# A change to a kernel

A Trainium2 kernel in Tile for eight cores. Each change is traced through the code before it is run; then its result is given, and at the end why.

## The inputs

From the reference program:

~~~python
D_MODEL = 1024
BATCH = 1
SEQ = 1024
DEPTH = 1
N_META = 16
BLOCK = 128
HEAD_DIM = 64
ROPE_THETA = 10000.0
EPS = 1e-6
NEG_INF = -1e30
SA_HEADS = 8
SA_KV_HEADS = 1
TOPK_MAX = 256
IDX_HEADS = 4
IDX_DIM = 64
SW_HEADS = 8
SW_KV_HEADS = 2
WINDOW = 128
D_FF = 2816
IN_SIZES = (
    SA_HEADS * HEAD_DIM,
    SA_KV_HEADS * HEAD_DIM,
    SA_KV_HEADS * HEAD_DIM,
    IDX_HEADS * IDX_DIM,
    IDX_DIM,
    IDX_HEADS,
    SW_HEADS * HEAD_DIM,
    SW_KV_HEADS * HEAD_DIM,
    SW_KV_HEADS * HEAD_DIM,
    D_MODEL,
    D_MODEL,
)
IN_WIDTH = int(sum(IN_SIZES))
IN_SPLITS = tuple(int(v) for v in np.cumsum(IN_SIZES)[:-1])
kernel_name = "hybrid_dsa_swa_sink_macaron_meta"
_drawn_inputs = setup_float32
def setup_float32(seed: int = 0) -> dict:
    key = jax.random.key(0)
    ks = jax.random.split(key, 20)
    f32 = jnp.float32
    nrm = lambda k, shape, fan_in: jax.random.normal(k, shape, f32) * (fan_in ** -0.5)
    gain = lambda k, shape: 1.0 + 0.01 * jax.random.normal(k, shape, f32)
    L = DEPTH
    return {
        "x": jax.random.normal(ks[0], (BATCH, SEQ, D_MODEL), f32),
        "meta_tokens": jax.random.normal(ks[1], (N_META, D_MODEL), f32),
        "norm_ffn1": gain(ks[2], (L, D_MODEL)),
        "w_ffn1_gate": nrm(ks[3], (L, D_MODEL, D_FF), D_MODEL),
        "w_ffn1_up": nrm(ks[4], (L, D_MODEL, D_FF), D_MODEL),
        "w_ffn1_down": nrm(ks[5], (L, D_FF, D_MODEL), D_FF),
        "norm_mix": gain(ks[6], (L, D_MODEL)),
        "w_in": nrm(ks[7], (L, D_MODEL, IN_WIDTH), D_MODEL),
        "sinks": 0.5 * jax.random.normal(ks[8], (L, SW_HEADS), f32),
        "w_branch_sparse": nrm(ks[9], (L, SA_HEADS * HEAD_DIM, D_MODEL), SA_HEADS * HEAD_DIM),
        "w_branch_swa": nrm(ks[10], (L, SW_HEADS * HEAD_DIM, D_MODEL), SW_HEADS * HEAD_DIM),
        "w_out": nrm(ks[11], (L, D_MODEL, D_MODEL), D_MODEL),
        "norm_ffn2": gain(ks[12], (L, D_MODEL)),
        "w_ffn2_gate": nrm(ks[13], (L, D_MODEL, D_FF), D_MODEL),
        "w_ffn2_up": nrm(ks[14], (L, D_MODEL, D_FF), D_MODEL),
        "w_ffn2_down": nrm(ks[15], (L, D_FF, D_MODEL), D_FF),
        "norm_final": gain(ks[16], (D_MODEL,)),
    }
def setup_float32(seed=0):
    import zlib
    import numpy as np
    out = dict(_drawn_inputs(seed))
    spreads = {}
    factors = {'norm_ffn1': 8.0, 'norm_mix': 8.0, 'sinks': 8.0, 'norm_ffn2': 8.0, 'norm_final': 5.712}
    for name, (base, spread) in spreads.items():
        noise = np.random.default_rng([zlib.crc32(name.encode()), seed]).standard_normal(out[name].shape)
        drawn = base * np.exp(spread * noise) if base else spread * noise
        out[name] = __import__('jax').numpy.asarray(drawn.astype(out[name].dtype))
    for name, factor in factors.items():
        out[name] = (out[name] * factor).astype(out[name].dtype)
    return out
def setup_inputs():
    return {k: jnp.asarray(v).astype(jnp.bfloat16) for k, v in setup_float32(0).items()}
~~~

## The kernel

This version passes the check below. Parts that the changes do not touch are left out, as marked.

~~~python
import ml_dtypes
import numpy as np
from concourse import mybir
import concourse.bass as bass
from concourse.kernels.custom_comms.operand import DstId, remote_transfer
from concourse.libnrt import PhysicalAddress, get_dma_mask_from_physical, logical_to_physical_core_id
BF = mybir.dt.bfloat16
F16 = mybir.dt.float16
F32 = mybir.dt.float32
AF = mybir.ActivationFunctionType
OP = mybir.AluOpType
AX = mybir.AxisListType
NK = 1040
DFF = 2816
ASC = 1.0 / 16.0
TINY = 1e-30
NTER = 8
NH = 11
def input_shard_spec():
    return {
        "w_ffn1_gate": (None, None, "hbm"),
        "w_ffn1_up": (None, None, "hbm"),
        "w_ffn1_down": (None, "hbm", None),
    }
# ... lines 25 to 55 left out
def kernel(tc, ins, outs):
# ... lines 57 to 59 left out
        def __init__(self, engine):
            self.engine = engine
        def __getattr__(self, name):
            call = getattr(self.engine, name)
            def run(*args, **kw):
                return tc.keep_in_program_order(call(*args, **kw))
            return run
    V, A, G, PE, SP = (InOrder(e) for e in (nc.vector, nc.scalar, nc.gpsimd, nc.tensor, nc.sync))
    GROUPS = [list(range(8))]
    tab_np, kpos_np, swm_np, rt_np = _tables()
    NT = tab_np.shape[-1]
# ... lines 71 to 85 left out
    BIG = {"act1", "swp", "gates", "mb"}
    with bigp as bigp, pool as pool, tpool as tpool, t4 as t4, t2 as t2, wpool as wpool, pp as pp, pp2 as pp2:
        def bank(shape, dt=F32, name="bk"):
            return pp.tile(shape, dt, name=name, tag="bk")
        def bank2(dt=F32, name="bk2"):
            return pp2.tile([128, 2, 512 if dt == F32 else 1024], dt, name=name, tag="bk2")
        def wtile(shape, name):
            return wpool.tile(shape, BF, name=name, tag="w")
        def C(shape, dt, name):
            if name in T4:
                return t4.tile(shape, dt, name=name, tag="t4")
            if name in BIG:
                return bigp.tile(shape, dt, name=name, tag="bg")
            if name in T2:
                return t2.tile(shape, dt, name=name, tag="t2")
            return pool.tile(shape, dt, name=name)
        idbf = C([128, 128], BF, "idbf")
        gr = C([24, 128], BF, "gr")
        A.dma_start(out=idbf[:], in_=t_idbf[:, :])
        A.dma_start(out=gr[0:8, :], in_=ins["norm_ffn1"][0].rearrange("(k p) -> k p", p=128))
# ... lines 106 to 121 left out
        def w_cols(src, c0, n, name):
            t = wtile([128, 8, 256], name)
            SP.dma_start(out=t[:, :, 0:n], in_=src[:, c0 : c0 + n].rearrange("(k p) c -> p k c", p=128))
            return t
        def w_rows(src, r0, name, nb=2):
            t = wtile([128, 2, 1024], name)
            SP.dma_start(out=t[:, 0:nb, :], in_=src[r0 : r0 + 128 * nb, :].rearrange("(b p) c -> p b c", p=128))
            return t
# ... lines 130 to 136 left out
        def late_consts():
            SP.dma_start(out=tabs[:], in_=t_tab[bass.ds(pid * 130, 128), :])
            SP.dma_start(out=kpos[:], in_=t_kpos[:, :].broadcast_to([128, NK]))
            SP.dma_start(out=tabT[:].rearrange("p a f -> p (a f)"), in_=t_rt[bass.ds(pid * 128, 128), :])
            SP.dma_start(out=swm[:], in_=t_swm[bass.ds(pid * 128, 128), :])
            SP.dma_start(out=sink8[:], in_=ins["sinks"][:, :].broadcast_to([128, 8]))
            SP.dma_start(out=gfin[:], in_=ins["norm_final"][:].unsqueeze(0).broadcast_to([128, 1024]))
            G.tensor_copy(id32[:], idbf[:])
# ... lines 145 to 149 left out
        def heat(n, src, w=128):
            ps = bank([128, w], name="heat")
            for i in range(n):
                PE.matmul(ps[:], lhsT=ones_bf[:], rhs=src[:, 0:w], start=True, stop=True)
        tick = C([128, 32], BF, "tick")
        ticks = []
        def mark(src):
            i = len(ticks)
            ticks.append(i)
            V.tensor_copy(tick[:, i : i + 1], src)
        def heat_marked(n):
            i = len(ticks) - 1
            ps = bank([128, 512], name="heat")
            for _ in range(n):
                PE.matmul(ps[:], lhsT=ones_bf[:], rhs=tick[:, i : i + 1].broadcast_to([128, 512]), start=True, stop=True)
        def heat_wide(n):
            ps = bank([128, 512], name="heat")
            for _ in range(n):
                PE.matmul(ps[:].rearrange("p (a b) -> p a b", a=4), lhsT=ones_bf[:], rhs=idbf[:].unsqueeze(1).broadcast_to([128, 4, 128]), start=True, stop=True)
# ... lines 169 to 181 left out
        def rsq(n, P):
            A.activation(sss[n][:], sss[n][:], AF.Abs_reciprocal_sqrt, scale=1.0 / 1024.0, bias=eps[0:P, :])
# ... lines 184 to 218 left out
        CH = [(256 * c, 2) for c in range(5)] + [(1280, 1)]
        cb, cb2 = C([128, NK], F32, "cb"), C([128, NK], F32, "cb2")
        for ci, (c0, nb) in enumerate(CH):
            g_t = w_cols(ins["w_ffn1_gate"][0], c0, 128 * nb, f"f1g{ci}")
            u_t = w_cols(ins["w_ffn1_up"][0], c0, 128 * nb, f"f1u{ci}")
            for b in range(nb):
                gu = bank2()
                for s_, wt in enumerate((g_t, u_t)):
                    for k in range(8):
                        PE.matmul(gu[:, s_, 0:260], lhsT=wt[:, k, 128 * b : 128 * b + 128], rhs=u1[:, k, :], start=(k == 0), stop=(k == 7))
                sg = tpool.tile([128, 260], F32, name="sg")
                A.activation(sg[:], gu[:, 0, 0:260], AF.Silu)
# ... lines 231 to 238 left out
            if ci == 2:
                V.tensor_tensor_reduce(sm8[:], sink8[:], tabs[:, 257 + 8 + NTER : 265 + 8 + NTER], 1.0, 0.0, OP.mult, OP.add, accum_out=sinkp[:])
                V.tensor_scalar(cnt0[:], tabs[:, 256:257], 1.0, 256.0, OP.add, OP.max)
        wd1 = [w_rows(ins["w_ffn1_down"][0], c0, f"f1d{ci}", nb) for ci, (c0, nb) in enumerate(CH)]
        def w_in_cols(c0, name, n=256, after=None):
            wt = wtile([128, 8, 256], name)
            if after is not None:
                G.tensor_copy(wt[0:1, 0, 0:1], after)
            SP.dma_start(out=wt[:, :, 0:n], in_=wi_[:, c0 : c0 + n].rearrange("(k p) c -> p k c", p=128))
            return wt
        wk = wtile([128, 8, 256], "wk")
        for c0, at, n in ((512, 0, 64), (896, 64, 68), (576, 132, 64)):
# ... lines 251 to 260 left out
        def down1(ps, d, c0):
            for f in range(NH):
                PE.matmul(ps, lhsT=wd1[f // 2][:, f % 2, 128 * d : 128 * d + 128], rhs=act1[:, f, c0 : c0 + 130], start=(f == 0), stop=(f == NH - 1))
# ... lines 264 to 267 left out
        h1 = C([128, 8, 130], F32, "h1")
        sq = C([128, 8, 130], BF, "sq")
        with tc.collective(replica_groups=GROUPS, shared_outs=[recv[:], pz[:]], sems=2) as cc:
            s0, s1 = cc.sems
# ... lines 272 to 291 left out
        def norm_T(hT, gi, n, name, finish, tail):
            hg = C([128, 8, n], F32, "hg_" + name)
            rr = C([128, n], F32, "rr_" + name)
            gk = lambda k: gT[:, 8 * gi + k : 8 * gi + k + 1]
            for t in range(4):
                finish(t)
                A.activation(sq[:, 2 * t : 2 * t + 2, 0:n], hT[:, 2 * t : 2 * t + 2, 0:n], AF.Square)
                for k in (2 * t, 2 * t + 1):
                    G.tensor_scalar(hg[:, k, :], hT[:, k, 0:n], gk(k), 1.0, OP.mult, OP.mult)
            rb = bank([128, n])
            for e in range(8):
                PE.matmul(rb[:], lhsT=ones_bf[:], rhs=sq[:, e, 0:n], start=(e == 0), stop=(e == 7))
            tail()
            A.activation(rr[:], rb[:], AF.Abs_reciprocal_sqrt, bias=eps[:])
            u = C([128, 8, n], F16, name)
            for k0, k1 in ((0, 4), (4, 6)):
                V.tensor_tensor(u[:, k0:k1, :], hg[:, k0:k1, :], rr[:].unsqueeze(1).broadcast_to([128, k1 - k0, n]), OP.mult)
            for k in (6, 7):
                G.tensor_tensor(u[:, k, :], hg[:, k, :], rr[:], OP.mult)
            return u
        A.activation(warm[:], eps[:], AF.Abs_reciprocal_sqrt)
        own = {}
        def own_down(t):
            own[t] = ps = bank2()
            for i in range(2):
                down1(ps[:, i, 0:130], 2 * t + i, 0)
        own_down(0)
        own_down(1)
        def add_peer(hf):
            s_ = slice(4 * hf, 4 * hf + 4)
            V.scalar_tensor_tensor(hx[:, s_, 0:128], recv[:, s_, 2:130], 0.5 / ASC, xT[:, s_, 0:128], OP.mult, OP.add)
            V.scalar_tensor_tensor(hx[:, s_, 128:130], recv[:, s_, 0:2], 0.5 / ASC, xT[:, s_, 128:130], OP.mult, OP.add)
# ... lines 324 to 327 left out
        def fin1(t):
            V.scalar_tensor_tensor(h1[:, 2 * t : 2 * t + 2, :], own[t][:, :, 0:130], 0.5 / ASC, hx[:, 2 * t : 2 * t + 2, :], OP.mult, OP.add)
            if t < 2:
                own_down(t + 2)
            if t == 1:
                add_peer(1)
        u2 = norm_T(h1, 1, 130, "u2", fin1, lambda: heat(10, idbf))
        A.activation(warm[:], eps[:], AF.Tanh)
        def rope_apply(E, src, tab, H, tag):
            t1 = tpool.tile([128, H, 64], F32, name="rt1_" + tag, tag="rt1", bufs=1)
            t2_ = tpool.tile([128, H, 64], F32, name="rt2_" + tag, tag="rt2", bufs=1)
            E.tensor_tensor(t1[:], src, tab[:, 0:64].unsqueeze(1).broadcast_to([128, H, 64]), OP.mult)
            E.tensor_tensor(t2_[:, :, 0:32], src[:, :, 32:64], tab[:, 64:96].unsqueeze(1).broadcast_to([128, H, 32]), OP.mult)
            E.tensor_tensor(t2_[:, :, 32:64], src[:, :, 0:32], tab[:, 96:128].unsqueeze(1).broadcast_to([128, H, 32]), OP.mult)
            return t1, t2_
        vrow, vmet = C([128, 192], F16, "vrow"), C([2, 192], F16, "vmet")
        wiv = C([128, 4], F32, "wiv")
        kown = [C([128, 130], F16, f"kown{s_}") for s_ in range(2)]
        def kproj(ps, c0, c1, rhs):
            for k in range(8):
                PE.matmul(ps, lhsT=u2[:, k, c0:c1], rhs=rhs(k), start=(k == 0), stop=(k == 7))
        def keys_mm(s_):
            held = []
            for wt, at in (((wk, w2)[s_], 0), (wks, 128 * s_)):
                ps = bank([128, 130])
                for k in range(8):
                    PE.matmul(ps[:], lhsT=wt[:, k, at : at + 128], rhs=u2[:, k, :], start=(k == 0), stop=(k == 7))
                held.append(ps)
            return held
        def keys_rope(s_, held):
            kt = [tpool.tile([128, 130], F32, name=f"kt{i}", tag=f"kt{i}", bufs=1) for i in range(2)]
            for i in range(2):
                V.tensor_tensor(kt[i][:], held[i][:], tabT[:, i, :], OP.mult)
            V.tensor_tensor(kown[s_][:], kt[0][:], kt[1][:], OP.add)
        def vals_mm(c0, c1):
            ps = bank([128, 196])
            kproj(ps[0 : c1 - c0, 0:68], c0, c1, lambda k: wk[:, k, 128:196])
            kproj(ps[0 : c1 - c0, 68:196], c0, c1, lambda k: w2[:, k, 128:256])
            return ps
        qir = C([128, 4, 64], F16, "qir")
        qiT = C([128, 4, 128], F16, "qiT")
        hk = keys_mm(0)
        keys_rope(0, hk)
        pq = bank2()
        kproj(pq[:, 0, 0:256], 0, 128, lambda k: wqi[:, k, :])
        hk = keys_mm(1)
        t1, t2_ = rope_apply(V, pq[:, 0, 0:256].rearrange("p (h d) -> p h d", h=4), tabs, 4, "qi")
        V.tensor_tensor(qir[:], t1[:], t2_[:], OP.add)
        keys_rope(1, hk)
        heat(4, idbf)
        pqt = bank([128, 4, 128], F16)
        for h in range(4):
            PE.transpose(pqt[64:128, h, :], qir[:, h, :], id16[:])
# ... lines 381 to 384 left out
        KT = [C([128, 8, 130], F16, f"KT{s_}") for s_ in range(2)]
        VT = C([128, 8, 192], F16, "VT")
        VM = C([16, 192], F16, "VM")
        with tc.collective(replica_groups=GROUPS, shared_outs=[KT[0][:], KT[1][:], VT[:]], sems=3) as cc:
            i0, i1 = (cc.remote_dma_broadcast_einops(KT[s_][:], kown[s_][:], remote_sem=cc.sems[s_], repeat="R p f -> S p R f") for s_ in range(2))
            i2 = cc.remote_dma_broadcast_einops(VT[:], vrow[:], remote_sem=cc.sems[2], repeat="R (j i) f -> S (R i) j f", sizes={"j": 8})
            cc.wait_inc(cc.sems[0], i0, acquire=[KT[0][:]])
            cc.wait_inc(cc.sems[1], i1, acquire=[KT[1][:]])
            cc.wait_inc(cc.sems[2], i2, acquire=[VT[:]])
        kaT = C([128, NK], F16, "kaT")
        ksT = C([128, NK], F16, "ksT")
        def by_block(s_, p0, p1):
            return KT[s_][p0:p1, :, 0:128].rearrange("p c (b i) -> p b c i", b=8)
        def by_meta(s_, p0, p1):
            return KT[s_][p0:p1, :, 128:130]
        def order(E, dst, p0, p1, s_):
            E.tensor_copy(dst[p0:p1, 16:NK].rearrange("p (b c i) -> p b c i", b=8, c=8), by_block(s_, p0, p1))
            E.tensor_copy(dst[p0:p1, 0:16].rearrange("p (c i) -> p c i", c=8), by_meta(s_, p0, p1))
        vv, vvm = C([128, 8, 65], F16, "vv"), C([16, 65], F16, "vvm")
        G.memset(vv[:, :, 64:65], 1.0)
        G.memset(vvm[:, 64:65], 1.0)
        G.memset(kaT[64:128, :], 0.0)
        G.memset(kaT[64:65, :], -1.0)
        wg.append(w_in_cols(1732 + 256, "gw1", after=KT[1][0:1, 0, 0:1]))
        wg += [w_in_cols(1732 + 256 * t, f"gw{t}") for t in range(2, 8)]
        wbw = [w_rows(ins["w_branch_swa"][0], 256 * t, f"wbw{t}") for t in range(2)]
        wbs = [w_rows(ins["w_branch_sparse"][0], 256 * t, f"wbs{t}") for t in range(2)]
        wo = [w_rows(ins["w_out"][0], 256 * t, f"wo{t}") for t in range(4)]
        order(G, ksT, 0, 128, 1)
        order(G, kaT, 0, 64, 0)
        held = {}
        def q_proj(i, ws, t):
            if t == 0:
                held["q", i] = bank([128, 512])
            kproj(held["q", i][:, 256 * t : 256 * t + 256], 0, 128, lambda k: ws[t][:, k, :])
        S = C([128, NK], F32, "S")
        relm = C([128, 4, 16], F32, "relm")
        psm = bank([128, 4, 16])
        for hh in range(4):
            PE.matmul(psm[:, hh, :], lhsT=qiT[64:128, hh, :], rhs=by_meta(0, 64, 128), start=True, stop=True, skip_group_check=True)
        A.activation(relm[:], psm[:], AF.Relu)
        for h in range(4):
            rel = t4.tile([128, 1024], F32, name="rel", tag="t4")
            ps = bank2()
            for c in range(2):
                PE.matmul(ps[:, c, :], lhsT=qiT[64:128, h, :], rhs=by_block(0, 64, 128)[:, 4 * c : 4 * c + 4], start=True, stop=True)
            if h == 0:
                for hh in range(4):
                    V.scalar_tensor_tensor(S[:, 0:16], relm[:, hh, :], wiv[:, hh : hh + 1], cb[:, 0:16] if hh == 0 else S[:, 0:16], OP.mult, OP.add)
            A.activation(rel[:].rearrange("p (c f) -> p c f", c=2), ps[:], AF.Relu)
            V.scalar_tensor_tensor(S[:, 16:NK], rel[:], wiv[:, h : h + 1], cb[:, 16:NK] if h == 0 else S[:, 16:NK], OP.mult, OP.add)
            if h == 1:
                pvm = vals_mm(128, 130)
# ... lines 438 to 441 left out
            if h == 3:
                q_proj(1, wqa, 0)
                q_proj(1, wqa, 1)
        with tc.collective(replica_groups=GROUPS, shared_outs=[VM[:]], sems=1) as cc:
            i3 = cc.remote_dma_broadcast_einops(VM[:], vmet[:], remote_sem=cc.sems[0], repeat="R i f -> S (R i) f")
            cc.wait_inc(cc.sems[0], i3, acquire=[VM[:]])
        qsb = C([128, 2, 512], F32, "qsb")
        qsr = C([128, 4, 2, 64], F16, "qsr")
        qar = C([128, 8, 64], F16, "qar")
        qsT = C([128, 8, 4, 16], F16, "qsT")
        qaT = C([128, 8, 128], F16, "qaT")
        G.memset(qaT[64:128], 0.0)
        gates = C([128, 16, 128], F16, "gates")
        swp = C([128, 8, 256], F16, "swp")
        owT = C([128, 4, 128], F16, "owT")
        wmx, wneg, wsum, wsk, wr = (C([128, 8], F32, "w" + s) for s in ("mx", "neg", "sum", "sk", "r"))
        dg = C([128, 8, 128], F16, "dg")
        tab8 = tabs[:, 128:256]
        def q_rope(i):
            src = qsb[:, i, :].rearrange("p (h d) -> p h d", h=8)
            t1, t2_ = rope_apply(G, src, tab8, 8, "q8")
            if i == 0:
                for v in range(2):
                    G.tensor_tensor(qsr[:].rearrange("p g v d -> p v g d")[:, v], t1[:, 4 * v : 4 * v + 4, :], t2_[:, 4 * v : 4 * v + 4, :], OP.add)
            else:
                G.tensor_tensor(qar[:], t1[:], t2_[:], OP.add)
        def qs_mm():
            held["pst"] = pst = bank([128, 4, 128], F16)
            for g in range(4):
                PE.transpose(pst[:, g, :], qsr[:, g, :, :], id16[:])
        def qs_cp():
            A.copy(qsT[:].rearrange("p j g i -> p g j i"), held["pst"][:].rearrange("p g (j i) -> p g j i", j=8))
        def qa_mm():
            held["pat"] = pat = bank([64, 8, 128], F16)
            for h in range(8):
                PE.transpose(pat[:, h, :], qar[:, h, :], id16[:])
        def qa_cp():
            A.copy(qaT[0:64], held["pat"][:])
        def sw_qk(t_):
            held[t_] = ps = bank2()
            for jj in range(4):
                j = 4 * t_ + jj
                o = ps[:, jj // 2, 256 * (jj % 2) : 256 * (jj % 2) + 256]
                k0 = 0 if j == 0 else 16 + 128 * (j - 1)
                kn = 144 if j == 0 else 256
                for v in range(2):
                    PE.matmul(
                        o[64 * v : 64 * v + 64, 0:kn], lhsT=qsT[64 * v : 64 * v + 64, j], rhs=ksT[64 * v : 64 * v + 64, k0 : k0 + kn],
                        start=(jj % 2 == 0), stop=False, skip_group_check=True,
                    )
                PE.matmul(o, lhsT=idbf[:], rhs=swm[:, 256:512] if j == 0 else swm[:, 0:256], start=False, stop=(jj % 2 == 1), skip_group_check=True)
        def sw_max(t_):
            V.tensor_reduce(wmx[:, 4 * t_ : 4 * t_ + 4], held[t_][:].rearrange("p b (j k) -> p (b j) k", j=2), AX.X, OP.max)
        def sw_neg():
            G.tensor_scalar(wneg[:], wmx[:], sinkp[:], -1.0, OP.max, OP.mult)
            G.tensor_scalar(wsk[:], wneg[:], sinkp[:], None, OP.add)
        def sw_exp(j0, j1):
            for j in range(j0, j1):
                o = held[j // 4][:, (j % 4) // 2, 256 * (j % 2) : 256 * (j % 2) + 256]
                A.activation(swp[:, j, :], o, AF.Exp, bias=wneg[:, j : j + 1], accum_out=wsum[:, j : j + 1])
        def sw_sum():
            G.tensor_tensor(wr[:], wsk[:], wsum[:], OP.add)
        def sw_norm():
            V.reciprocal(wr[:], wr[:])
            for j in range(8):
                if j % 2 == 0:
                    A.activation(dg[:, j, :], id16[:], AF.Copy, scale=wr[:, j : j + 1])
                else:
                    G.tensor_scalar(dg[:, j, :], id16[:], wr[:, j : j + 1], 1.0, OP.mult, OP.mult)
        def sw_pv(j):
            if j == 0:
                held["o"] = bank([128, 512])
            if j % 2 == 0:
                held["pt"] = bank([128, 2, 256], name="pt")
                PE.matmul(held["pt"][:].rearrange("p a (b c) -> p (a b) c", b=2), lhsT=ones_bf[:], rhs=idbf[:].unsqueeze(1).broadcast_to([128, 4, 128]), start=True, stop=True)
            pt = held["pt"][:, j % 2, :]
            for kb in range(2):
                k0 = 128 * kb if j else 16 * kb
                PE.matmul(pt[:, 128 * kb : 128 * kb + 128], lhsT=swp[:, j, k0 : k0 + 128], rhs=dg[:, j, :], start=True, stop=True, skip_group_check=True)
            if j % 2:
                pts = tpool.tile([128, 2, 256], F16, name="pts", bufs=3)
# ... lines 523 to 525 left out
        def sw_pv2(j):
            pow_, pts = held["o"], held["pts", j]
            for v in range(2):
                for h2_ in range(2):
                    for kb in range(2):
                        kn = 16 if (j == 0 and kb == 0) else 128
                        vsrc = VM[:, 64 + 64 * v : 128 + 64 * v] if kn == 16 else VT[:, j - 1 + kb, 64 + 64 * v : 128 + 64 * v]
                        rhs = pts[0:kn, kb, 64 * v : 64 * v + 64].rearrange("p (a e i) -> p e a i", a=2, e=2)[:, h2_]
                        PE.matmul(
                            pow_[64 * h2_ : 64 * h2_ + 64, :].rearrange("p (a q) -> p a q", a=4)[:, 2 * v : 2 * v + 2, 16 * j : 16 * j + 16],
                            lhsT=vsrc, rhs=rhs, start=(kb == 0), stop=(kb == 1), skip_group_check=True,
                        )
        def gate_mm(t):
            held["g", t] = ps = bank([128, 2, 128])
            for b in range(2):
                for k in range(8):
                    PE.matmul(ps[:, b, :], lhsT=wg[t][:, k, 128 * b : 128 * b + 128], rhs=u2[:, k, 0:128], start=(k == 0), stop=(k == 7))
        def gate(t):
            A.activation(gates[:, 2 * t : 2 * t + 2, :], held["g", t][:], AF.Tanh, scale=0.5)
        sm = {}
        def s1_(name, w=1):
            if name not in sm:
                sm[name] = C([128, w], F32, "sm_" + name)
            return sm[name]
        junk = C([128, NK], BF, "junk")
        junkA = C([128, NK], BF, "junkA")
        rmax, rmin, c1, c2 = s1_("rmax"), s1_("rmin"), s1_("c1"), s1_("c2")
        A.copy(qsb[:, 0, :], held["q", 0][:])
        q_rope(0)
        G.tensor_copy(vv[:, :, 0:64], VT[:, :, 0:64])
        G.tensor_copy(vvm[:, 0:64], VM[:, 0:64])
        for t in range(2):
            gate_mm(t)
        A.activation(junkA[:], S[:], AF.Sign, bias=npiv[:, 0:1], accum_out=c1[:])
        A.activation(junkA[:], S[:], AF.Sign, bias=npiv[:, 1:2], accum_out=c2[:])
        junk32 = C([128, NK], F32, "junk32")
        V.tensor_tensor_reduce(junk32[:], S[:], cb2[:], 1.0, 3e38, OP.add, OP.min, accum_out=rmin[:])
        V.tensor_reduce(rmax[:], S[:], AX.X, OP.max)
        A.copy(qsb[:, 1, :], held["q", 1][:])
        q_rope(1)
        gate(0)
        gate(1)
        g1, g2, n2, ta, tb, lob, hib, ca = (s1_(x) for x in ("g1", "g2", "n2", "ta", "tb", "lob", "hib", "ca"))
        CT = 512.0 - NK
        V.tensor_scalar(g1[:], c1[:], CT, None, OP.is_ge)
        V.tensor_scalar(g2[:], c2[:], CT, None, OP.is_ge)
# ... lines 572 to 578 left out
        NTS = 2 * NTER + 1
# ... lines 580 to 587 left out
        def first_count():
            G.tensor_scalar(c1[:], c1[:], 0.5, 0.5 * NK, OP.mult, OP.add)
            G.tensor_scalar(c2[:], c2[:], 0.5, 0.5 * NK, OP.mult, OP.add)
            G.tensor_tensor(ca[:], c2[:], cnt0[:], OP.subtract)
            G.tensor_scalar(cnt0[:], ca[:], g2[:], cnt0[:], OP.mult, OP.add)
            G.tensor_tensor(ca[:], c1[:], cnt0[:], OP.subtract)
            G.tensor_scalar(cnts[:, 0:1], ca[:], g1[:], cnt0[:], OP.mult, OP.add)
        first_count()
        beside = [
            lambda: (gate_mm(2), qs_mm(), gate_mm(3), gate(2)),
            lambda: (qs_cp(), gate(3), sw_qk(0), qa_mm(), sw_qk(1)),
            lambda: (sw_max(0), gate_mm(4)),
            lambda: (qa_cp(), gate(4), sw_max(1), sw_neg(), gate_mm(5), gate_mm(6)),
            lambda: (sw_exp(0, 2), gate(5), gate_mm(7)),
            lambda: (sw_exp(2, 5),),
            lambda: (sw_exp(5, 8), A.activation(wsk[:], wsk[:], AF.Exp), sw_sum()),
            lambda: (sw_norm(), gate(6), gate(7)),
        ]
        for k in range(NTER):
# ... lines 607 to 609 left out
            if k == 0:
                L = ts[:, 0:1]
            elif k < NTER - 1:
                V.scalar_tensor_tensor(Ls[:, k : k + 1], uA[:], L, uB[:], OP.add, OP.add)
                L = Ls[:, k : k + 1]
# ... lines 615 to 625 left out
            if k == 0:
                heat_marked(3)
        psx = bank([128, 8, 16])
        for h in range(8):
            PE.matmul(psx[:, h, :], lhsT=qaT[:, h, :], rhs=kaT[:, 0:16], start=(h == 0), stop=False, skip_group_check=True)
        idb = idbf[:].unsqueeze(1)
        mx, mxm = C([128, 8], F32, "mx"), C([128, 8], F32, "mxm")
        maug = C([128, 8], F16, "maug")
        qks = {}
        def qk(h, masked=False):
            qks[h] = ps = bank2()
            for c in range(2):
                PE.matmul(ps[:, c, :], lhsT=qaT[:, h, :], rhs=kaT[:, 16 + 512 * c : 528 + 512 * c], start=True, stop=not masked, skip_group_check=masked)
        def qk_mask(h):
            for c in range(2):
                PE.matmul(qks[h][:, c, :], lhsT=idbf[:], rhs=selb[:, 16 + 512 * c : 528 + 512 * c], start=False, stop=True, skip_group_check=True)
        def rowmax(h):
            V.tensor_tensor_reduce(
                junk[:, 0:1024], qks.pop(h)[:].rearrange("p c f -> p (c f)"), selb[:, 16:NK], 1.0, -3e38, OP.add, OP.max,
                accum_out=mx[:, h : h + 1],
            )
        def max_copy(h):
            A.copy(junkA[:, 0:1024].rearrange("p (c f) -> p c f", c=2), qks.pop(h)[:])
        def max_copied(h):
            V.tensor_scalar(junk[:, 0:1024], junkA[:, 0:1024], 0.0, None, OP.add, OP.max, accum_out=mx[:, h : h + 1])
        qk(0)
        qk(1, True)
        def sw_values():
            for j in (0, 1, 2, 3, 4, 5):
                sw_pv(j)
            for j in (0, 1):
                sw_pv2(j)
            for j in (6, 7):
                sw_pv(j)
            for j in (2, 3, 4, 5):
                sw_pv2(j)
        def sw_last():
            sw_pv2(6)
            sw_pv2(7)
            A.copy(owT[:], held["o"][:].rearrange("p (a q) -> p a q", a=4))
            for hf in range(2):
                G.tensor_scalar(gates[:, 8 + 4 * hf : 12 + 4 * hf, :], gates[:, 8 + 4 * hf : 12 + 4 * hf, :], 1.0, 1.0, OP.add, OP.mult)
        lm, cm, cnt = s1_("lm", NTS), s1_("cm", NTS), s1_("cnt")
        V.tensor_scalar(cnts[:, 1:NTS].rearrange("p (k t) -> p k t", t=2)[:, :, 1], sbs[:], -0.5, 0.5 * NK, OP.mult, OP.add)
        V.tensor_scalar(lm[:], cnts[:], 256.0, -2e30, OP.is_lt, OP.mult)
        V.tensor_tensor_reduce(cm[:], lm[:], ts[:], 1.0, -3e38, OP.add, OP.max, accum_out=lo[:])
        V.tensor_scalar(lm[:], cnts[:], 256.0, 1e6, OP.is_lt, OP.mult)
        V.tensor_scalar(junk32[:], S[:], lo[:], -2e30, OP.is_lt, OP.mult)
        V.tensor_tensor_reduce(cm[:], lm[:], cnts[:], 1.0, 3e38, OP.add, OP.min, accum_out=cnt[:])
        V.tensor_tensor(junk32[:], junk32[:], S[:], OP.subtract)
        m8, ex, oh, thr = s1_("m8", 8), s1_("ex"), s1_("oh", 8), s1_("thr")
        V.tensor_scalar(ex[:], cnt[:], -255.0, None, OP.add)
        sw_values()
        V.max(m8[:], junk32[:])
        V.tensor_scalar(oh[:], tabs[:, 257:265], ex[:], -2e30, OP.is_ge, OP.mult)
        V.tensor_tensor_reduce(s1_("oj", 8)[:], oh[:], m8[:], 1.0, -3e38, OP.subtract, OP.max, accum_out=thr[:])
        selb = C([128, NK], BF, "selb")
        V.tensor_scalar(selb[:], S[:], thr[:], -1e30, OP.is_lt, OP.mult)
        qk_mask(1)
        PE.matmul(psx[:], lhsT=idbf[:], rhs=selb[:, 0:16].unsqueeze(1).broadcast_to([128, 8, 16]), start=False, stop=True, skip_group_check=True)
        rowmax(0)
        max_copy(1)
        V.tensor_reduce(mxm[:], psx[:], AX.X, OP.max)
        sw_last()
        def join_max(h0, h1):
            V.tensor_tensor(maug[:, h0:h1], mx[:, h0:h1], mxm[:, h0:h1], OP.max)
        def maxima_T(h0, h1, E):
            pmg = bank([128, 4, 128], F16)
            for i in range(h1 - h0):
                PE.transpose(pmg[64:65, i, :], maug[:, h0 + i : h0 + i + 1], id16[:])
            (E.copy if E is A else E.tensor_copy)(qaT[64:65, h0:h1], pmg[64:65, 0 : h1 - h0])
        STEPS = [[None], [0], [1], [2], [3], [4, 5], [6, 7]]
        rin = C([128, 8, 1], F32, "rin")
        on = C([128, 8, 64], F16, "on")
        oT = C([128, 4, 128], F16, "oT")
        pend = []
        def attend(g, between):
            po = bank([128, 260], name="po")
            def pv(pT, blocks, qv, last):
                for i, b in enumerate(blocks):
                    kn = 16 if b is None else 128
                    for h in range(4):
                        if len(blocks) == 1:
                            lhsT = pT[0:kn, h, qv:128]
                        else:
                            lhsT = pT[:].rearrange("p h q -> p (h q)")[:, 64 * (4 * i + h) : 64 * (4 * i + h) + 64]
                        PE.matmul(
                            po[qv:128, 65 * h : 65 * h + 65], lhsT=lhsT, rhs=vvm[:] if b is None else vv[:, b, :],
                            start=(b is None and h == 0), stop=last and i == len(blocks) - 1, skip_group_check=True,
                        )
            for n_, blocks in enumerate(STEPS):
                q0 = 0 if blocks[0] is None else 16 * blocks[0]
                qv = 64 if q0 >= 64 else 0
                nq = 128 - q0
                nb = len(blocks)
                pT = tpool.tile([128, 4, 128], F16, name="pT", bufs=4)
                pst = bank([128, 512], name="sc")
                if nb == 1:
                    if q0 > qv:
                        G.memset(pT[:, :, qv:q0], 0.0)
                    kn = 16 if blocks[0] is None else 128
                    views = [(pst[0:kn, :].rearrange("p (h q) -> p h q", h=4)[:, :, 0:nq], blocks[0])]
                    ein, eout = views[0][0], pT[0:kn, :, q0:128]
                else:
                    pv_ = pT[:].rearrange("p h q -> p (h q)").rearrange("p (b h q) -> p b h q", b=2, h=4)
                    if q0 > qv:
                        G.memset(pv_[:, :, :, 0 : q0 - qv], 0.0)
                    sv = pst[:, 0 : 8 * nq].rearrange("p (b h q) -> p b h q", b=2, h=4)
                    views = [(sv[:, i], b) for i, b in enumerate(blocks)]
                    ein = pst[:, 0 : 8 * nq].rearrange("p (x q) -> p x q", x=8)
                    eout = pT[:].rearrange("p h q -> p (h q)").rearrange("p (x q) -> p x q", x=8)[:, :, q0 - qv : 64]
                for i, (ps, b) in enumerate(views):
                    k0, kn = (0, 16) if b is None else (16 + 128 * b, 128)
                    PE.matmul(ps, lhsT=kaT[:, k0 : k0 + kn], rhs=qaT[:, 4 * g : 4 * g + 4, q0:128], start=True, stop=False, skip_group_check=True)
                    PE.matmul(ps, lhsT=selb[:, k0 : k0 + kn], rhs=idb[:, :, q0:128].broadcast_to([128, 4, nq]), start=False, stop=True, skip_group_check=True)
                A.activation(eout, ein, AF.Exp)
                pend.append(lambda a=(pT, blocks, qv, n_ == len(STEPS) - 1): pv(*a))
                if len(pend) > 2:
                    pend.pop(0)()
                if n_ in between:
                    between[n_]()
            if g == 1:
                while pend:
                    pend.pop(0)()
            return po
        def finish_heads(g, po):
            s_ = slice(4 * g, 4 * g + 4)
            pv4 = po[:, 0:260].rearrange("p (h d) -> p h d", h=4)
            V.reciprocal(rin[:, s_, :], pv4[:, :, 64:65])
            V.tensor_tensor(on[:, s_, :], pv4[:, :, 0:64], rin[:, s_, :].broadcast_to([128, 4, 64]), OP.mult)
        def heads_T(g):
            pot = bank([128, 2, 128], F16)
            for i in range(2):
                PE.transpose(pot[:, i, :], on[:, 4 * g + 2 * i : 4 * g + 2 * i + 2, :], id16[:])
            A.copy(oT[:, 2 * g : 2 * g + 2, :], pot[:])
        def branch(ps, wt, o_, ks, halves=range(2)):
            for hf in halves:
                for dd in range(4):
                    d = 4 * hf + dd
                    for k in ks:
                        PE.matmul(
                            ps[hf][:, 0:512].rearrange("p (d q) -> p d q", d=4)[:, dd, :], lhsT=wt[k // 2][:, k % 2, 128 * d : 128 * d + 128],
                            rhs=o_[:, k, :], start=(k == 0 and dd == 0), stop=(k == 3), skip_group_check=True,
                        )
        mb = C([128, 8, 128], F32, "mb")
        held_pb = {}
        def gated_mm(hf):
            held_pb[hf] = bank([128, 512], name="pb")
            branch(held_pb, wbw, owT, range(4), [hf])
        max_copied(1)
        qk(2)
        qk(3, True)
        qk_mask(3)
        rowmax(2)
        max_copy(3)
        join_max(0, 3)
        gated_mm(0)
        qk(4)
        A.copy(mb[:, 0:4, :], held_pb[0][:].rearrange("p (d q) -> p d q", d=4))
        G.tensor_tensor(mb[:, 0:4, :], mb[:, 0:4, :], gates[:, 8:12, :], OP.mult)
        maxima_T(0, 3, A)
        max_copied(3)
        join_max(3, 4)
        maxima_T(3, 4, A)
        qk(5)
        rowmax(4)
        rowmax(5)
        def gated_rest():
            V.tensor_tensor(mb[:, 4:8, :], held_pb[1][:].rearrange("p (d q) -> p d q", d=4), gates[:, 12:16, :], OP.mult)
        po0 = attend(0, {
            0: lambda: (qk(6), rowmax(6), join_max(4, 7)),
            1: lambda: (qk(7), rowmax(7), join_max(7, 8)),
            3: lambda: gated_mm(1),
            4: lambda: (maxima_T(4, 7, A), gated_rest()),
            5: lambda: maxima_T(7, 8, V),
        })
        pa = [bank2() for _ in range(2)]
        pah = [t[:, 0, :] for t in pa]
        po1 = attend(1, {
            1: lambda: finish_heads(0, po0),
            4: lambda: heads_T(0),
        })
        branch(pah, wbs, oT, range(2))
        finish_heads(1, po1)
        heads_T(1)
        branch(pah, wbs, oT, range(2, 4))
        A.activation(warm[:], eps[:], AF.Abs_reciprocal_sqrt)
        mg = C([128, 8, 128], F16, "mg")
        def merge_a(t):
            s_ = slice(2 * t, 2 * t + 2)
            ma = tpool.tile([128, 2, 128], F32, name="ma", bufs=4)
            pv_ = pah[t // 2].rearrange("p (d q) -> p d q", d=4)[:, 2 * (t % 2) : 2 * (t % 2) + 2, :]
            V.scalar_tensor_tensor(ma[:], gates[:, s_, :], 1.0, pv_, OP.add, OP.mult)
            return lambda E: E.tensor_tensor(mg[:, s_, :], ma[:], mb[:, s_, :], OP.add)
        m0, m1 = merge_a(0), merge_a(1)
        m1(G)
        m0(V)
        m3 = merge_a(3)
        m3(G)
        merge_a(2)(V)
        h2 = C([128, 8, 128], F32, "h2")
        pw = [bank([128, 2, 128]) for _ in range(4)]
        def out_mm(t, i, k):
            d = 2 * t + i
            PE.matmul(
                pw[t][:, i, :], lhsT=wo[k // 2][:, k % 2, 128 * d : 128 * d + 128], rhs=mg[:, k, :],
                start=(k == 0 and i == 0), stop=(k == 7), skip_group_check=True,
            )
        for k in range(4):
            for d in range(8):
                out_mm(d // 2, d % 2, k)
        for d in range(8):
            for k in (4, 5):
                out_mm(d // 2, d % 2, k)
        for d in range(8):
            for k in (6, 7):
                out_mm(d // 2, d % 2, k)
        def fin2(t):
            V.scalar_tensor_tensor(h2[:, 2 * t : 2 * t + 2, :], pw[t][:], 0.5, h1[:, 2 * t : 2 * t + 2, 0:128], OP.mult, OP.add)
        u3 = norm_T(h2, 2, 128, "u3", fin2, lambda: heat(10, idbf))
        A.activation(warm[:], warm[:], AF.Silu)
        h2r = C([128, 1024], F32, "h2r")
        acc = [bank([128, 512], name="acc") for _ in range(2)]
        pend = None
        nch = DFF // 256
        def down2(a, wdt, ch):
            for b in range(2):
                for hf in range(2):
                    PE.matmul(
                        acc[hf][:], lhsT=a[:, b, :], rhs=wdt[:, b, 512 * hf : 512 * hf + 512],
                        start=(ch == 0 and b == 0), stop=(ch == nch - 1 and b == 1),
                    )
        for ch in range(nch):
# ... lines 859 to 861 left out
            gu = bank2()
            for s_, wt in enumerate((g_t, u_t)):
                for b in range(2):
                    for k in range(8):
                        PE.matmul(gu[:, s_, 128 * b : 128 * b + 128], lhsT=wt[:, k, 128 * b : 128 * b + 128], rhs=u3[:, k, :], start=(k == 0), stop=(k == 7))
            sg = tpool.tile([128, 256], F32, name="sg")
            a = tpool.tile([128, 2, 128], F16, name="act2")
            A.activation(sg[:], gu[:, 0, 0:256], AF.Silu)
            V.scalar_tensor_tensor(a[:].rearrange("p b f -> p (b f)"), sg[:], ASC, gu[:, 1, 0:256], OP.mult, OP.mult)
            if pend is not None:
                down2(*pend)
            pend = (a, d_t, ch)
            if ch == 1:
                for hf in range(2):
                    ps = bank([128, 512])
                    for d in range(4):
                        PE.transpose(ps[:, 128 * d : 128 * d + 128], h2[:, 4 * hf + d, :], id32[:])
                    V.tensor_copy(h2r[:, 512 * hf : 512 * hf + 512], ps[:])
        A.activation(warm[:], eps[:], AF.Abs_reciprocal_sqrt)
        NY = 4
        W = 1024 // NY
# ... lines 883 to 896 left out
        with tc.collective(replica_groups=GROUPS, shared_outs=[t[:] for t in Ys], sems=NY) as cc:
            for t in range(NY):
                sl = slice(W * t, W * t + W)
                if t < 2:
                    A.activation(Ys[t][:, 0, :], z[:, sl], AF.Copy, scale=rf[:])
                else:
                    V.scalar_tensor_tensor(Ys[t][:, 0, :], h3[:, sl], rf[:], gfin[:, sl], OP.mult, OP.mult)
            for arm in tc.SwitchCoreId([mybir.EngineType.Pool], n=512):
                r = arm.logical % 8
                home = arm.logical - r
                def phys(q):
                    return logical_to_physical_core_id(home + q, arm.node_id_4, trn_type="TRN2")
                if r == 0:
                    arrivals = sum(get_dma_mask_from_physical(phys(q), phys(0)).bit_count() for q in range(1, 8))
# ... lines 911 to 927 left out
~~~

## The check

Each version is built for the chip and then run in the instruction-level simulator with its race detector on. The run must end, and the outputs must be finite and agree with the reference within bounds. A version can fail by a data race, a semaphore race, a deadlock, NaN or inf, wrong values, a read of memory that it has not written, or a refusal by the build. The simulator fills memory that was never written with NaN and refuses most reads of bytes that still belong to an earlier tile. Tile gives a tile its slot at its first write; tiles of one tag take their slots in the order in which the code first writes them, while other ready work may be reordered; a deadlock over slots is found when the kernel is built.

## Change 1, to the kernel above

~~~diff
--- before.py
+++ after.py
@@ -400,7 +400,7 @@
         def order(E, dst, p0, p1, s_):
             E.tensor_copy(dst[p0:p1, 16:NK].rearrange("p (b c i) -> p b c i", b=8, c=8), by_block(s_, p0, p1))
             E.tensor_copy(dst[p0:p1, 0:16].rearrange("p (c i) -> p c i", c=8), by_meta(s_, p0, p1))
-        vv, vvm = C([128, 8, 65], F16, "vv"), C([16, 65], F16, "vvm")
+        vv, vvm = C([128, 8, 65], F16, "vv"), C([128, 65], F16, "vvm")
         G.memset(vv[:, :, 64:65], 1.0)
         G.memset(vvm[:, 64:65], 1.0)
         G.memset(kaT[64:128, :], 0.0)
@@ -553,7 +553,8 @@
         A.copy(qsb[:, 0, :], held["q", 0][:])
         q_rope(0)
         G.tensor_copy(vv[:, :, 0:64], VT[:, :, 0:64])
-        G.tensor_copy(vvm[:, 0:64], VM[:, 0:64])
+        for h in range(4):
+            A.dma_start(out=vvm[32 * h : 32 * h + 16, 0:64], in_=VM[:, 0:64])
         for t in range(2):
             gate_mm(t)
         A.activation(junkA[:], S[:], AF.Sign, bias=npiv[:, 0:1], accum_out=c1[:])
@@ -680,7 +681,10 @@
         V.tensor_scalar(oh[:], tabs[:, 257:265], ex[:], -2e30, OP.is_ge, OP.mult)
         V.tensor_tensor_reduce(s1_("oj", 8)[:], oh[:], m8[:], 1.0, -3e38, OP.subtract, OP.max, accum_out=thr[:])
         selb = C([128, NK], BF, "selb")
+        selm = C([128, 4, 32], BF, "selm")
+        G.memset(selm[:], 0.0)
         V.tensor_scalar(selb[:], S[:], thr[:], -1e30, OP.is_lt, OP.mult)
+        G.tensor_copy(selm[:, :, 0:16], selb[:, 0:16].unsqueeze(1).broadcast_to([128, 4, 16]))
         qk_mask(1)
         PE.matmul(psx[:], lhsT=idbf[:], rhs=selb[:, 0:16].unsqueeze(1).broadcast_to([128, 8, 16]), start=False, stop=True, skip_group_check=True)
         rowmax(0)
@@ -703,14 +707,15 @@
             po = bank([128, 260], name="po")
             def pv(pT, blocks, qv, last):
                 for i, b in enumerate(blocks):
-                    kn = 16 if b is None else 128
                     for h in range(4):
-                        if len(blocks) == 1:
-                            lhsT = pT[0:kn, h, qv:128]
+                        if b is None:
+                            lhsT = pT[32 * h : 32 * h + 16, 0, :]
+                        elif len(blocks) == 1:
+                            lhsT = pT[:, h, qv:128]
                         else:
                             lhsT = pT[:].rearrange("p h q -> p (h q)")[:, 64 * (4 * i + h) : 64 * (4 * i + h) + 64]
                         PE.matmul(
-                            po[qv:128, 65 * h : 65 * h + 65], lhsT=lhsT, rhs=vvm[:] if b is None else vv[:, b, :],
+                            po[qv:128, 65 * h : 65 * h + 65], lhsT=lhsT, rhs=vvm[32 * h : 32 * h + 16, :] if b is None else vv[:, b, :],
                             start=(b is None and h == 0), stop=last and i == len(blocks) - 1, skip_group_check=True,
                         )
             for n_, blocks in enumerate(STEPS):
@@ -720,12 +725,17 @@
                 nb = len(blocks)
                 pT = tpool.tile([128, 4, 128], F16, name="pT", bufs=4)
                 pst = bank([128, 512], name="sc")
-                if nb == 1:
+                if blocks[0] is None:
+                    views = []
+                    ein, eout = pst[:, 0:128], pT[:, 0, :]
+                    PE.matmul(ein, lhsT=selm[:].rearrange("p h k -> p (h k)"), rhs=idbf[:], start=True, stop=False, skip_group_check=True)
+                    for h in range(4):
+                        PE.matmul(pst[32 * h : 32 * h + 16, 0:128], lhsT=kaT[:, 0:16], rhs=qaT[:, 4 * g + h, :], start=False, stop=True, skip_group_check=True)
+                elif nb == 1:
                     if q0 > qv:
                         G.memset(pT[:, :, qv:q0], 0.0)
-                    kn = 16 if blocks[0] is None else 128
-                    views = [(pst[0:kn, :].rearrange("p (h q) -> p h q", h=4)[:, :, 0:nq], blocks[0])]
-                    ein, eout = views[0][0], pT[0:kn, :, q0:128]
+                    views = [(pst[:, :].rearrange("p (h q) -> p h q", h=4)[:, :, 0:nq], blocks[0])]
+                    ein, eout = views[0][0], pT[:, :, q0:128]
                 else:
                     pv_ = pT[:].rearrange("p h q -> p (h q)").rearrange("p (b h q) -> p b h q", b=2, h=4)
                     if q0 > qv:
@@ -735,7 +745,7 @@
                     ein = pst[:, 0 : 8 * nq].rearrange("p (x q) -> p x q", x=8)
                     eout = pT[:].rearrange("p h q -> p (h q)").rearrange("p (x q) -> p x q", x=8)[:, :, q0 - qv : 64]
                 for i, (ps, b) in enumerate(views):
-                    k0, kn = (0, 16) if b is None else (16 + 128 * b, 128)
+                    k0, kn = 16 + 128 * b, 128
                     PE.matmul(ps, lhsT=kaT[:, k0 : k0 + kn], rhs=qaT[:, 4 * g : 4 * g + 4, q0:128], start=True, stop=False, skip_group_check=True)
                     PE.matmul(ps, lhsT=selb[:, k0 : k0 + kn], rhs=idb[:, :, q0:128].broadcast_to([128, 4, nq]), start=False, stop=True, skip_group_check=True)
                 A.activation(eout, ein, AF.Exp)
@@ -758,9 +768,9 @@
             for i in range(2):
                 PE.transpose(pot[:, i, :], on[:, 4 * g + 2 * i : 4 * g + 2 * i + 2, :], id16[:])
             A.copy(oT[:, 2 * g : 2 * g + 2, :], pot[:])
-        def branch(ps, wt, o_, ks, halves=range(2)):
+        def branch(ps, wt, o_, ks, halves=range(2), dds=range(4)):
             for hf in halves:
-                for dd in range(4):
+                for dd in dds:
                     d = 4 * hf + dd
                     for k in ks:
                         PE.matmul(
@@ -790,13 +800,22 @@
         qk(5)
         rowmax(4)
         rowmax(5)
-        def gated_rest():
-            V.tensor_tensor(mb[:, 4:8, :], held_pb[1][:].rearrange("p (d q) -> p d q", d=4), gates[:, 12:16, :], OP.mult)
+        def gated_part(i):
+            ps = bank([128, 512], name="pb")
+            for dd in range(2):
+                for k in range(4):
+                    d = 4 + 2 * i + dd
+                    PE.matmul(
+                        ps[:, 128 * dd : 128 * dd + 128], lhsT=wbw[k // 2][:, k % 2, 128 * d : 128 * d + 128], rhs=owT[:, k, :],
+                        start=(k == 0 and dd == 0), stop=(k == 3), skip_group_check=True,
+                    )
+            return lambda: V.tensor_tensor(
+                mb[:, 4 + 2 * i : 6 + 2 * i, :], ps[:, 0:256].rearrange("p (d q) -> p d q", d=2), gates[:, 12 + 2 * i : 14 + 2 * i, :], OP.mult
+            )
         po0 = attend(0, {
             0: lambda: (qk(6), rowmax(6), join_max(4, 7)),
             1: lambda: (qk(7), rowmax(7), join_max(7, 8)),
-            3: lambda: gated_mm(1),
-            4: lambda: (maxima_T(4, 7, A), gated_rest()),
+            4: lambda: maxima_T(4, 7, A),
             5: lambda: maxima_T(7, 8, V),
         })
         pa = [bank2() for _ in range(2)]
@@ -804,10 +823,15 @@
         po1 = attend(1, {
             1: lambda: finish_heads(0, po0),
             4: lambda: heads_T(0),
+            6: lambda: branch(pah, wbs, oT, range(2), [0]),
         })
-        branch(pah, wbs, oT, range(2))
         finish_heads(1, po1)
+        branch(pah, wbs, oT, range(2), [1])
+        gp0 = gated_part(0)
+        gp0()
         heads_T(1)
+        gp1 = gated_part(1)
+        gp1()
         branch(pah, wbs, oT, range(2, 4))
         A.activation(warm[:], eps[:], AF.Abs_reciprocal_sqrt)
         mg = C([128, 8, 128], F16, "mg")
@@ -817,11 +841,10 @@
             pv_ = pah[t // 2].rearrange("p (d q) -> p d q", d=4)[:, 2 * (t % 2) : 2 * (t % 2) + 2, :]
             V.scalar_tensor_tensor(ma[:], gates[:, s_, :], 1.0, pv_, OP.add, OP.mult)
             return lambda E: E.tensor_tensor(mg[:, s_, :], ma[:], mb[:, s_, :], OP.add)
-        m0, m1 = merge_a(0), merge_a(1)
-        m1(G)
-        m0(V)
-        m3 = merge_a(3)
+        merge_a(0)(V)
+        m1, m3 = merge_a(1), merge_a(3)
         m3(G)
+        m1(V)
         merge_a(2)(V)
         h2 = C([128, 8, 128], F32, "h2")
         pw = [bank([128, 2, 128]) for _ in range(4)]
@@ -835,10 +858,7 @@
             for d in range(8):
                 out_mm(d // 2, d % 2, k)
         for d in range(8):
-            for k in (4, 5):
-                out_mm(d // 2, d % 2, k)
-        for d in range(8):
-            for k in (6, 7):
+            for k in range(4, 8):
                 out_mm(d // 2, d % 2, k)
         def fin2(t):
             V.scalar_tensor_tensor(h2[:, 2 * t : 2 * t + 2, :], pw[t][:], 0.5, h1[:, 2 * t : 2 * t + 2, 0:128], OP.mult, OP.add)
~~~

### Trace

1. The diff, in order.
 - `vvm` grows from 16 to 128 partitions. Its memset of column 64 now spans 128 rows.
 - `G.tensor_copy(vvm...)` becomes four ACT-queue DMAs from `VM` into rows 32h..32h+15.
 - New tile `selm` [128,4,32] BF: zeroed, then columns 0:16 of each group are copied from `selb`.
 - `pv`: the meta block takes `lhsT = pT[32h:32h+16, 0, :]` and `rhs = vvm[32h:32h+16, :]`, output `po`.
 - `attend`: the meta step packs four heads into `pst[:, 0:128]` at rows 32h; the mask is seeded by a matmul with `selm`.
 - `branch` gains `dds`. `gated_rest` becomes `gated_part(0/1)`, run after attend(1), with `pb` banks.
 - Half 0 of the first `branch` moves to step 6 of attend(1). The merges and the `out_mm` loop are reordered.

2. `vvm`: are all bytes read also written? Reads are rows 32h..32h+15, columns 0:65, for h = 0..3: rows 0-15, 32-47, 64-79, 96-111. The DMAs write exactly those rows in columns 0:64 and the memset writes column 64. Rows 16-31 and the like keep unwritten columns, but no operand names them. `VM` is F16 [16,192], so no cast is asked of the ACT queue, and both sides are SBUF. `VM` was acquired by `cc.wait_inc(cc.sems[0], i3, acquire=[VM[:]])` earlier. The DMA writes a tile that Tile tracks, so its completion is waited for before the matmul. This closes.

3. `selm`: `G.memset(selm[:], 0.0)` writes all 128 columns, then `G.tensor_copy` replaces columns 32h..32h+15 after `V.tensor_scalar(selb...)`. Both GpSimd instructions serve the same partitions and touch SBUF only. It grows the pool by 256 bytes per partition; the total cannot be formed from the printed lines.

4. Meta scores, group g. `PE.matmul(ein, lhsT=selm..., rhs=idbf[:], start=True)` gives out[32h+k, q] = selm[q, h, k]: M = 128, N = 128. Rows 32h+16..32h+31 receive 0. Is anything left unwritten for the Exp over 128 rows? No, the seeding write covers every partition and columns 0:128, and sets the bits in all four quadrants.
 The four score matmuls then have K = 128, M = 16 and outputs at 0, 32, 64, 96 with `start=False`, so they add onto the mask. Row 64 of `kaT` still carries -1 against the maximum in `qaT`. These four are column tiles with all rows in use, in disjoint quadrants; the Trainium skill's PSUM page states that different column tiles may access one bank at once. The scores close. The padding rows become exp(0) = 1 and `pv` never reads them.

5. The `pv` of the meta block, n_ = 0: `blocks = [None]`, qv = 0. The loop over h:
 - h=0: lhsT `pT[0:16, 0, :]`, rhs `vvm[0:16, :]`, output `po[0:128, 0:65]`, start=True.
 - h=1: lhsT `pT[32:48, 0, :]`, rhs `vvm[32:48, :]`, output `po[0:128, 65:130]`, start=False.
 - h=2: rows 64:80, output columns 130:195.
 - h=3: rows 96:112, output columns 195:260.
 The start partitions 0/32/64/96 are legal and both operands agree. Column arithmetic: 260 floats = 1040 bytes, one bank. By value the result is right: h=0 clears the bank's bits, h=1..3 overwrite disjoint columns, and later blocks accumulate.

6. Can these four matmuls be in the array together? Each has K = 16, so each occupies one 32-row group, and the four groups are 0, 1, 2, 3. Before the change all four had `pT[0:kn, h, qv:128]` starting at partition 0 and so shared a row group. The Trainium skill's TensorE page states that matmuls landing in distinct row groups run concurrently, starting about 4 ns apart. All four write the same bank of `po`, and with M = 128 all four quadrants of it. The PSUM page states that different row tiles may not access one bank at the same time, that software must synchronise them, and that such writes into one bank × quadrant raise the collision error at 4 or more fp32 columns per matmul. Here there are 65 columns.

7. Does anything order them? They are four adjacent `PE.matmul` calls on one queue. `keep_in_program_order` fixes issue order only. Tile orders two TensorE instructions by queue order alone, which its own rule says is not enough across row tiles. No semaphore, different bank or other instruction stands between h=0 and h=1. The neighbours in `pend` come before or after the whole group. The pattern occurs in both attend(0) and attend(1), on every core. The suspicion does not close.

8. Other row-tiled code for contrast: `sw_qk` has rows 64v with outputs at `o[64v:64v+64]`, so its two row tiles sit in different quadrants. The new `po` writes have no such separation.

9. `gated_part`: gp0 writes `mb[:, 4:6]` from d = 4, 5, and gp1 writes `mb[:, 6:8]` from d = 6, 7, with gates 12:14 and 14:16. `merge_a(2)` and `merge_a(3)` read them later. `owT` and `wbw` are written long before. Banks: each `pb` tile is read at once by V, and `finish_heads(1, po1)` is ahead of it on V, so PE waits only on earlier work. No cycle is seen.

10. `branch` at step 6 of attend(1): `oT[:, 0:2]` comes from `heads_T(0)` at step 4. `pah[0]` gets start at k=0, dd=0, and half 1 later starts its own tile. k = 2, 3 follow after `heads_T(1)`, and the stop is at k = 3. The `pa` slots were freed by `rowmax(7)`.

11. Merges: `m1(V)`, `m3(G)`, and 0 and 2 on V cover `mg` 0:8, and `ma` has 4 buffers. `out_mm` over range(4, 8) per d visits each (d, k) once, with start only at k=0, i=0.

12. Weighing: values, coverage, slots and flags close. One fault stands: steps 5-7, four row tiles writing one PSUM bank across the same quadrants with nothing between them. It occurs at the first `pv` of attend(0), on every schedule. The forecast is a PSUM bank conflict reported as a race; the remaining doubt is whether the detector follows row groups.

Verdict before the run: it fails with a data race (chance of passing: 27 in 100).

### Result

The version failed with a data race.

~~~text
concourse.bass_interp.WorkerRaceCondition: Worker process crashed during simulation: 1 (exit code 1), 2 (exit code 1), 3 (exit code 1), 4 (exit code 1), 5 (exit code 1), 6 (exit code 1), 7 (exit code 1), 8 (exit code 1)
Worker 1 raised bass_rust.PsumBankConflict: PSUM bank conflict (core 0): PE WRITE(po_1928) and the earlier PE WRITE(po_1928) both use PSUM bank 2, partitions 0-31, and nothing orders them: the earlier instruction is PE instruction #1782 and engine PE is only synchronized with PE instructions through #1764. PSUM collision: two Tensor Engine matmuls from different row tiles (stationary operands at SBUF partitions 0 and 32, tiling mode 32x128) write the same PSUM bank quadrant (partitions 0-127 and 0-127) without ordering. The PE array runs different row tiles of one tiling mode concurrently; on  [cut]
Prior Instruction I-1958 :  PE Matmult wait:S[DMAHW7_88]>=96 out=[dt.float32@po_1928_set:[[260, 128], [1, 65]]] in=[dt.float16@vvm_1198_set:[[65, 16], [1, 65]], dt.float16@pT_1929_set:[[512, 16], [1, 128]]] start_tensor_calc=True stop_tensor_calc=False tile_size=(32, 128) tile_position=(0, 0) ldweights=False  update:S[PE_88]++1 layer=timed_kernel
Current Instruction I-1959 :  PE Matmult wait:S[DMAHW0_88]>=112 out=[dt.float32@po_1928_set+65:[[260, 128], [1, 65]]] in=[dt.float16@vvm_1198_set+2080:[[65, 16], [1, 65]], dt.float16@pT_1929_set+16384:[[512, 16], [1, 128]]] start_tensor_calc=False stop_tensor_calc=False tile_size=(32, 128) tile_position=(32, 0) ldweights=False  update:S[PE_88]++1 layer=timed_kernel
Prior Instruction Traceback:
File "kernel.py", line 815, in kernel
po0 = attend(0, {
File "kernel.py", line 754, in attend
pend.pop(0)()
File "kernel.py", line 752, in <lambda>
pend.append(lambda a=(pT, blocks, qv, n_ == len(STEPS) - 1): pv(*a))
~~~

## Trying a fix

Steps 5 to 7 found it: I-1958 (row 0, columns 0:65 of po_1928) and I-1959 (row 32, columns from 65) are heads 0 and 1 of the meta `pv`, both on partitions 0-127 of bank 2. One 128-row matmul over a block-diagonal `vvm` removes the row tiles.

~~~diff
--- before.py
+++ after.py
@@ -401,7 +401,9 @@
             E.tensor_copy(dst[p0:p1, 16:NK].rearrange("p (b c i) -> p b c i", b=8, c=8), by_block(s_, p0, p1))
             E.tensor_copy(dst[p0:p1, 0:16].rearrange("p (c i) -> p c i", c=8), by_meta(s_, p0, p1))
-        vv, vvm = C([128, 8, 65], F16, "vv"), C([128, 65], F16, "vvm")
+        vv, vvm = C([128, 8, 65], F16, "vv"), C([128, 4, 65], F16, "vvm")
         G.memset(vv[:, :, 64:65], 1.0)
-        G.memset(vvm[:, 64:65], 1.0)
+        V.memset(vvm[:], 0.0)
+        for h in range(4):
+            V.memset(vvm[32 * h : 32 * h + 16, h, 64:65], 1.0)
         G.memset(kaT[64:128, :], 0.0)
         G.memset(kaT[64:65, :], -1.0)
@@ -555,5 +557,5 @@
         G.tensor_copy(vv[:, :, 0:64], VT[:, :, 0:64])
         for h in range(4):
-            A.dma_start(out=vvm[32 * h : 32 * h + 16, 0:64], in_=VM[:, 0:64])
+            A.dma_start(out=vvm[32 * h : 32 * h + 16, h, 0:64], in_=VM[:, 0:64])
         for t in range(2):
             gate_mm(t)
@@ -708,14 +710,18 @@
             def pv(pT, blocks, qv, last):
                 for i, b in enumerate(blocks):
+                    if b is None:
+                        PE.matmul(
+                            po[:, 0:260], lhsT=pT[:, 0, :], rhs=vvm[:].rearrange("p h d -> p (h d)"),
+                            start=True, stop=False, skip_group_check=True,
+                        )
+                        continue
                     for h in range(4):
-                        if b is None:
-                            lhsT = pT[32 * h : 32 * h + 16, 0, :]
-                        elif len(blocks) == 1:
+                        if len(blocks) == 1:
                             lhsT = pT[:, h, qv:128]
                         else:
                             lhsT = pT[:].rearrange("p h q -> p (h q)")[:, 64 * (4 * i + h) : 64 * (4 * i + h) + 64]
                         PE.matmul(
-                            po[qv:128, 65 * h : 65 * h + 65], lhsT=lhsT, rhs=vvm[32 * h : 32 * h + 16, :] if b is None else vv[:, b, :],
-                            start=(b is None and h == 0), stop=last and i == len(blocks) - 1, skip_group_check=True,
+                            po[qv:128, 65 * h : 65 * h + 65], lhsT=lhsT, rhs=vv[:, b, :],
+                            start=False, stop=last and i == len(blocks) - 1, skip_group_check=True,
                         )
             for n_, blocks in enumerate(STEPS):
~~~

The meta block now has K = 128 and one write of columns 0:260, so no two row tiles meet in `po`. Padding rows of `pT` hold exp(0) = 1 and meet written zeros; each head's 16 rows meet values only in its own 65 columns. `vvm` grows from 130 to 520 bytes per partition, and the pool's total rests on left-out lines. That space, or a fault hidden later in the run, is the main risk. Chance of passing: 82 in 100.

The patched version passed the check.

The run confirms that one 128-row matmul into `po[:, 0:260]` clears the conflict and that the larger `vvm` fits; the patched version was not run on a chip. This cures the fault. It gives up the row-group overlap of four 16-row matmuls, and keeps the packed scores and single Exp. No printed line shows another place to mend. Neither the move of the `vvm` memsets to `V` nor any other hunk was tested alone.

## Why change 1 failed

The deciding rule is on the Trainium skill's PSUM page and repeated in the message: different row tiles may not access one bank at the same time, and software must order them. Disjoint columns do not help. Before the change all four operands started at partition 0 and shared one row group. A chip would be harmed: that page measured error 1004 at 4 or more fp32 columns per matmul, and here there are 65.

The trace in hindsight. Steps 5 to 7 decided it and hold.

Step 10 is imprecise in "The `pa` slots were freed by `rowmax(7)`": `pa = [bank2() for _ in range(2)]` takes two slots, and `rowmax(7)` releases only the tile of `qk(7)`; the other comes from an earlier tile such as that of `qk(6)`, freed by `rowmax(6)`. The number of slots is not printed. No verdict rested on it.

The pass of the patched version, which keeps the `selm` seeding and the `gated_part` hunks, settles the pool total of step 3 and the slots of step 10 for the check alone.

To carry over. When a change moves matmul operands with few contraction rows to start partitions 0, 32, 64 and 96, check whether their outputs share a PSUM bank and quadrant; disjoint columns and queue order do not separate row tiles.
